# A change to a kernel

A Trainium2 kernel in raw Bass. Each change is traced through the code before it is run; then its result is given, and at the end why.

## The inputs

From the reference program:

~~~python
D_MODEL = 1024
BATCH = 1
SEQ = 512
DEPTH = 2
N_MIXERS = 2
N_A = (DEPTH + 1) // 2
N_B = DEPTH // 2
MLA_HEADS = 16
MLA_Q_RANK = 512
MLA_KV_RANK = 256
MLA_NOPE = 64
MLA_ROPE = 32
MLA_V = 64
MLA_IN = MLA_Q_RANK + MLA_KV_RANK + MLA_ROPE
DSA_HEADS = 16
DSA_KV_HEADS = 4
DSA_GROUP = DSA_HEADS // DSA_KV_HEADS
DSA_HEAD_DIM = 64
IDX_HEADS = 8
IDX_DIM = 64
TOPK_MAX = 256
DSA_IN = (DSA_HEADS * DSA_HEAD_DIM + 2 * DSA_KV_HEADS * DSA_HEAD_DIM
          + IDX_HEADS * IDX_DIM + IDX_DIM + IDX_HEADS)
MEM_LEN = 256
XA_HEADS = 4
XA_HEAD_DIM = D_MODEL // XA_HEADS
FFN_HIDDEN = -(-8 * D_MODEL // (3 * 256)) * 256
REL_BUCKETS = 32
REL_MAX_DIST = 128
Q_BLOCK = 128
ROPE_BASE = 10000.0
LN_EPS = 1e-5
RMS_EPS = 1e-6
ALPHA = (2 * DEPTH) ** 0.25
BETA = (8 * DEPTH) ** -0.25
gather_rows = jax.vmap(lambda table, idx: table[idx])
DEPTH_2 = 1
ATTN_W = D_MODEL // 2
N_ATTN_HEADS = 8
HEAD_DIM = ATTN_W // N_ATTN_HEADS
POOL_W = D_MODEL - ATTN_W
D_FF = 2816
CONV_W = 3
def setup_inputs(seed=0):
    out = dict(first_inputs(seed))
    for name, value in second_inputs(seed + 1).items():
        if name != "x":
            out[name + "_2"] = value
    return out
def setup_inputs(seed=0):
    import zlib
    import numpy as np
    out = dict(_drawn_inputs(seed))
    spreads = {}
    factors = {'mla_q_norm': 8.0,
     'mla_kv_norm': 8.0,
     'norm1_g_2': 8.0,
     'norm2_g_2': 8.0,
     'pool_scale_2': 3.237,
     'ffn_conv_b_2': 8.0,
     'final_g_2': 2.878}
    for name, (base, spread) in spreads.items():
        noise = np.random.default_rng([zlib.crc32(name.encode()), seed]).standard_normal(out[name].shape)
        drawn = base * np.exp(spread * noise) if base else spread * noise
        out[name] = __import__('jax').numpy.asarray(drawn.astype(out[name].dtype))
    for name, factor in factors.items():
        out[name] = (out[name] * factor).astype(out[name].dtype)
    return out
~~~

## The kernel

This version passes the check below. Parts that the changes do not touch are left out, as marked.

~~~python
from contextlib import ExitStack
import numpy as np
import concourse.bass as bass
from concourse import mybir
ALU = mybir.AluOpType
ACT = mybir.ActivationFunctionType
F32 = mybir.dt.float32
F32R = mybir.dt.float32r
BF16 = mybir.dt.bfloat16
I32 = mybir.dt.int32
P = 128
S, D, MEM = 512, 1024, 256
DC = D // P
NQ = S // P
DEPTH = 2
ALPHA = (2 * DEPTH) ** 0.25
LN_EPS, RMS_EPS = 1e-5, 1e-6
QRANK, KVRANK, NOPE, ROPE, HEADS = 512, 256, 64, 32, 16
MLA_SCALE = (NOPE + ROPE) ** -0.5
FF = 2816
FC = FF // P
TOPK = 128
BUCKETS, REL_MAX = 32, 128
IDXH = 8
# ... lines 25 to 27 left out
TAKEN = -3.0e38
UW = 2048
# ... lines 30 to 39 left out
UNIT0, TILE0, UNITS, TILES = {}, {}, {}, {}
_u, _t = 0, 4
for _name, _nu, _nt in STAGES:
    UNIT0[_name], TILE0[_name], UNITS[_name], TILES[_name] = _u, _t, _nu, _nt
# ... lines 44 to 46 left out
LOADED = []
# ... lines 48 to 52 left out
FILL0 = {n: 8 * i for i, n in enumerate(FILLS)}
LNS = [f"ln{i}" for i in range(6)]
# ... lines 55 to 71 stand in the diff
_c = 0
for _name, _n in (("ln_g", 48), ("ln_b", 48), ("q_norm", 4), ("kv_norm", 2), ("norm1", 8), ("norm2", 8), ("final", 8)):
    COLS[_name] = _c
# ... lines 75 to 77 left out
    COLS[_name] = _c
    _c += _n
COLS["conv_w0"], COLS["conv_w1"], COLS["conv_w2"] = 256, 300, 384
K_ID, K_PERM, K_ONES, K_CM, K_CNT = 0, 128, 256, 384, 896
K_FREQ, K_THR = 960, 961
K_SEL = 968
K_FOLD = 1224
# ... lines 85 to 114 left out
def build_program(nc, A, consts, out):
    ctx = ExitStack()
    with ctx:
        def sem(name):
            return ctx.enter_context(nc.semaphore(name))
# ... lines 120 to 131 left out
        RAW = keep("RAW", [P, 2, UW])
        WH = keep("WH", [P, 2, UW], F32R)
        WL = keep("WL", [P, 2, UW], F32R)
        XT = keep("XT", [P, DC, S])
        COL = keep("COL", [P, 432])
        KC = keep("KC", [P, K_N])
        MODC = keep("MODC", [P, 48])
        MODP = keep("MODP", [P, 24, 4])
        CA = keep("CA", [P, 8])
        G1 = keep("G1", [P, 8])
        G2 = keep("G2", [P, 8])
        EPS = keep("EPS", [P, 4])
        BF = keep("BF", [P, 1])
        MX = keep("MX", [P, 4])
        NM = keep("NM", [P, 4])
# ... lines 147 to 151 left out
        XH = keep("XH", [P, DC, S], F32R)
        XL = keep("XL", [P, DC, S], F32R)
# ... lines 154 to 158 left out
        ONES = KC[:, K_ONES:K_ONES + P]
        FOLD = KC[:, K_FOLD:K_FOLD + 32]
# ... lines 161 to 163 left out
        ZB = at("ZB", [P, DC, S], arena)
        SQ = at("SQ", [P, 4, S], arena + 16 * KB)
        SQ2 = [SQ, at("SQ2", [P, 4, S], arena + 28 * KB)]
# ... lines 167 to 170 left out
        SG = at("SG", [P, 2, S], arena + 88 * KB)
        HF = at("HF", [P, 2, S], arena + 92 * KB)
# ... lines 173 to 250 left out
        bank = [ctx.enter_context(nc.psum_tensor(f"bank{i}", [P, 512], F32)) for i in range(8)]
        w_loaded = [sem("w_loaded0"), sem("w_loaded1")]
        slot_cleared = sem("slot_cleared")
        w_hi = sem("w_hi")
        w_split = sem("w_split")
        tile_ready = sem("tile_ready")
        tile_free = sem("tile_free")
        unit_used = sem("unit_used")
        y_ready = sem("y_ready")
        y_free = sem("y_free")
# ... lines 261 to 265 left out
        tap_done = sem("tap_done")
        conv_acc = sem("conv_acc")
# ... lines 268 to 335 left out
        mod_step = sem("mod_step")
        mod_mm = sem("mod_mm")
        mod_out = sem("mod_out")
# ... lines 339 to 341 left out
        pool_dve = sem("pool_dve")
# ... lines 343 to 348 stand in the diff
        gate_squared = sem("gate_squared")
        gate_summed = sem("gate_summed")
        half_var = sem("half_var")
        half_std = sem("half_std")
        half_scaled = sem("half_scaled")
        half_affine = sem("half_affine")
        half_hi = sem("half_hi")
        half_split = sem("half_split")
# ... lines 357 to 363 left out
        MOD_N = 48 // DEPTH
        KV_CHUNKS = {3: (0, 1), 4: (2, 3), 5: (4, 5), 6: (6,), 7: (7,)}
        MOD_S = 11
        BOFF = [0, 128, 384, 768]
# ... lines 368 to 373 left out
            return bank[(2 if name[:2] == "xa" else 4) + i % 2]
# ... lines 375 to 380 stand in the diff
            return ap.bitcast(F32)
# ... lines 382 to 441 left out
        for layer in range(DEPTH):
# ... lines 443 to 559 left out
        def next_lo(dve, name, i, j):
            u = UNIT0[name] + 2
            if isinstance(i, int) and u + i >= N_UNITS:
                return
            split_lo(dve, u + i, (UNIT0[name] + j) % 2)
        @block.tensor
        def _(pe):
# ... lines 567 to 587 left out
            def xpairs(hi=XH, lo=XL, nch=DC, c0=0):
                return [(hi[:, c0 + c, :], lo[:, c0 + c, :]) for c in range(nch)]
# ... lines 590 to 642 left out
            def half_squares(name, h):
                to = bank[5 + 2 * h][:, HALF[h]]
                for c in range(DC):
                    pe.wait_ge(half_squared, 8 * RANK[name, h] + c + 1)
                    mm = nc.tensor.matmul(to, ONES, half_square(c, h), start=(c == 0), stop=(c == DC - 1))
                mm.then_inc(half_var, 1)
# ... lines 649 to 654 left out
            def in_halves(name, xs, fill, amid=None):
                t = TILE0[name]
                slots = [(UNIT0[name] + u) % 2 for u in range(2)]
                for h in range(2):
                    for u in range(2):
                        if h == 0:
                            wait_unit(name, u)
                            for k in range(2):
# ... lines 663 to 672 stand in the diff
                                to = bank[(t + 2 * u + k) % 4][:, HALF[h]]
                                for m, (a, b) in enumerate(((wh, xh), (wh, xl), (wl, xh))):
                                    mm = nc.tensor.matmul(to, a, b, start=(c == 0 and m == 0),
# ... lines 676 to 681 stand in the diff
                pe.wait_ge(z_summed, SUMMED[int(name[2:])])
                nc.tensor.matmul(mean_bank[:, :], ONES, ZS[:, :], start=True, stop=False)
# ... lines 684 to 691 left out
            def memory_turn(layer):
                def behind(i, j):
# ... lines 694 to 696 left out
                    for c in range(DC):
# ... lines 698 to 700 left out
# ... lines 701 to 710 stand in the diff
# ... lines 711 to 901 left out
            def down_stage(f):
# ... lines 903 to 925 left out
# ... lines 926 to 941 stand in the diff
                for k in range(NQ):
                    t = tiles0 + k
# ... lines 944 to 950 stand in the diff
            tile_start(t)
            three(bank[t % 4][0:72, :], wcols(slot, 72, 0, 72), xpairs()).then_inc(tile_ready, 1)
# ... lines 953 to 1037 left out
            attention("dsa", 1, 16, dsa_logits, head_av("dsa", dsa_values), dsa_o_free, dsa_staged)
# ... lines 1039 to 1046 stand in the diff
            tile_start(t)
            three(bank[t % 4][:, :], wcols(slot, P, 0, P), xpairs()).then_inc(tile_ready, 1)
# ... lines 1049 to 1060 left out
            pe.wait_ge(tile_free, TILE0["fox_o"])
# ... lines 1062 to 1091 left out
        def _(act):
# ... lines 1093 to 1107 left out
            def after_unit(name, i, j, tiles_through):
                next_hi(act, name, i, j, tile_ready, tiles_through)
# ... lines 1110 to 1259 left out
            def ln(idx, var_bank, hi=True, then=None, later=False, amid=None):
                def col(what):
# ... lines 1262 to 1269 stand in the diff
                r = RSTD[:, HALF[h]]
                act.wait_ge(half_var, RANK[name, h] + 1)
                eps = 0 if name[0] == "l" else 1
                nc.scalar.activation(r, bank[5 + 2 * h][:, HALF[h]], ACT.Ln, bias=EPS[:, eps:eps + 1]).then_inc(half_std, 1)
                act.wait_ge(half_std, 2 * RANK[name, h] + 1)
                nc.scalar.activation(r, r, ACT.Exp, scale=-0.5).then_inc(half_std, 1)
            def half_shift(name, h, cs=range(DC)):
                idx = int(name[2:]) if name[0] == "l" else None
                for c in cs:
                    if idx is not None:
                        dst, g, b = XT, COLS["ln_g"] + 8 * idx + c, COLS["ln_b"] + 8 * idx + c
                        gain, offset = COL[:, g:g + 1], COL[:, b:b + 1]
                    else:
                        dst, b = ZB, (0 if name == "rms1" else 24) + c
                        gain, offset = (G1 if name == "rms1" else G2)[:, c:c + 1], MODC[:, b:b + 1]
                    act.wait_ge(half_scaled, 8 * RANK[name, h] + c + 1)
# ... lines 1286 to 1296 stand in the diff
                    act.wait_ge(mod_step, m * MOD_S - 3)
                act.dma_start(MB[:, :, :], mod_wv[:, :, bass.ds(m * P, P)]).then_inc(mod_loaded, 16)
# ... lines 1299 to 1338 left out
            def hidden(f):
                name = f"ffn_in{f}"
                def unit(i, j):
                    if f < DEPTH and not (isinstance(i, int) and i == 1):
                        mod_load(i + (MOD_N * f + 2))
# ... lines 1344 to 1369 stand in the diff
                for i in range(2):
# ... lines 1371 to 1373 left out
                down = f"ffn_down{f}"
# ... lines 1375 to 1470 left out
            def rms(name, ready, var_bank, gain, offset, hi, before=None):
# ... lines 1472 to 1489 stand in the diff
                    t = TILE0["fox_u"] + 2 * i + k
# ... lines 1491 to 1526 left out
            for g in range(4):
                act.wait_ge(tile_free, TILE0["fox_pool"] + g + 1)
# ... lines 1529 to 1539 stand in the diff
                else:
                    act.wait_ge(tile_free, TILE0["fox_o"] + DC)
# ... lines 1542 to 1551 left out
        def _(dve):
# ... lines 1553 to 1698 left out
            def proj_units(stage, gain=None, split_last=True, between=None):
                def unit(i, j):
                    for k in range(2):
                        t = i * 2 + (TILE0[stage] + k)
                        b = bank[(TILE0[stage] + 2 * j + k) % 4]
                        c = bass.ds(i * 2 + k, 1)
                        dve.wait_ge(tile_ready, t + 1)
                        if stage in ("xa_o0", "xa_o1", "fox_o") and (i, k) == (3, 1):
                            for h, cols in enumerate(HALF):
                                last = DC - 1
                                if gain is None:
                                    ins = nc.vector.scalar_tensor_tensor(
                                        out=ZB[:, last, cols], in0=XT[:, last, cols], scalar=ALPHA, in1=b[:, cols],
                                        op0=ALU.mult, op1=ALU.add)
                                else:
                                    ins = nc.vector.scalar_tensor_tensor(
                                        out=XT[:, last, cols], in0=b[:, cols], scalar=MODC[:, gain + last:gain + last + 1],
                                        in1=XT[:, last, cols], op0=ALU.mult, op1=ALU.add)
                                ins.then_inc(tile_free if h else half_in, 1)
                        elif gain is None:
                            nc.vector.scalar_tensor_tensor(out=ZB[:, c, :], in0=XT[:, c, :], scalar=ALPHA, in1=b[:, :],
                                                           op0=ALU.mult, op1=ALU.add).then_inc(tile_free, 1)
                        else:
                            nc.vector.scalar_tensor_tensor(out=XT[:, c, :], in0=b[:, :],
                                                           scalar=MODC[:, bass.ds(i * 2 + (gain + k), 1)], in1=XT[:, c, :],
                                                           op0=ALU.mult, op1=ALU.add).then_inc(tile_free, 1)
                    if split_last or not (isinstance(i, int) and i == 3):
                        next_lo(dve, stage, i, j)
                for i in range(4):
                    if between is not None:
                        between(i)
                    unit(i, i)
            def norm(name, src, mean_bank, ready, last_lo=None):
                k = NORM_I[name]
                if mean_bank is not None:
                    dve.wait_ge(mean_ready, k + 1)
                    for c in range(DC):
                        dve.wait_ge(*ready(c))
                        nc.vector.tensor_tensor(ZB[:, c, :], ZB[:, c, :], mean_bank[:, :], ALU.subtract).then_inc(centred, 1)
                    last_lo()
# ... lines 1739 to 1751 stand in the diff
# ... lines 1752 to 1755 left out
            def half_finish(name, h, src, out):
                dve.wait_ge(half_std, 2 * RANK[name, h] + 2)
                half_scale(name, h, src, 0)
                half_scale(name, h, src, 1)
                for c in range(DC):
# ... lines 1761 to 1771 stand in the diff
                nc.vector.tensor_tensor(XL[:, tile, :], src[:, tile, :], f32(XH[:, tile, :]),
                                        ALU.subtract).then_inc(x_split, 1)
# ... lines 1774 to 1799 left out
            def cross_attention(layer, stage):
# ... lines 1801 to 1817 left out
# ... lines 1818 to 1829 stand in the diff
                def unit(i, j):
# ... lines 1831 to 1856 stand in the diff
                    nc.vector.tensor_tensor(HL[:, bass.ds(i, 1), :], HF[:, j, :], f32(HH[:, bass.ds(i, 1), :]),
                                            ALU.subtract).then_inc(hid_split, 1)
# ... lines 1859 to 1865 left out
                down = f"ffn_down{f}"
                next_lo(dve, down, 0, 0)
# ... lines 1868 to 1873 stand in the diff
                        for h, cols in enumerate(HALF):
                            nc.vector.scalar_tensor_tensor(out=ZB[:, c, cols], in0=XT[:, c, cols], scalar=ALPHA,
                                                           in1=bank[c][:, cols], op0=ALU.mult,
                                                           op1=ALU.add).then_inc(y_free if h else half_in, 1)
# ... lines 1878 to 1897 stand in the diff
# ... lines 1898 to 1982 left out
# ... lines 1983 to 2001 stand in the diff
# ... lines 2002 to 2016 left out
                dve.wait_ge(tile_free, TILE0["fox_u"] + g + 1)
# ... lines 2018 to 2046 left out
            for g in range(4):
                dve.wait_ge(x_hi, x_hi0("fox_o") + g + 1)
# ... lines 2049 to 2056 stand in the diff
        @block.gpsimd
        def _(pool):
# ... lines 2059 to 2080 left out
            def mean_sum(idx, tile):
                for c in range(1, MEAN_TILES[idx]):
# ... lines 2083 to 2085 left out
                    nc.gpsimd.tensor_tensor(ZS[:, :], ZB[:, 0, :] if c == 1 else ZS[:, :], ZB[:, c, :],
                                            ALU.add).then_inc(z_summed, 1)
            def half_highs(name, h, src):
# ... lines 2089 to 2094 stand in the diff
                mean_sum(idx, lambda c: (y_free, DC * f + c + 1))
            def cross_attention(layer):
# ... lines 2097 to 2101 left out
                for c in range(1, DC):
                    pool.wait_ge(squared, 8 * k + c + 1)
                    if c > 1:
                        pool.wait_ge(sq_summed, 8 * k + c)
# ... lines 2106 to 2116 stand in the diff
            pool.dma_start(PI[:, :], A["positions"].broadcast_to((P, S))).then_inc(rel_in, 16)
# ... lines 2118 to 2160 left out
            def dsa_group(g):
                for i in range(16):
# ... lines 2163 to 2165 left out
                    cols = slice(BOFF[qb], BOFF[qb] + w)
# ... lines 2167 to 2169 left out
                dsa_group(g)
# ... lines 2171 to 2186 stand in the diff
            pool.wait_ge(gates_set, 2)
# ... lines 2188 to 2197 left out
            for c in range(1, DC - 1):
                pool.wait_ge(gate_squared, c + 1)
                if c > 1:
# ... lines 2201 to 2206 stand in the diff
        "dsa_w_in", "dsa_w_o", "xa_w_q", "xa_w_kv", "xa_w_o", "ffn_w_in", "ffn_w_down", "ln_g", "ln_b", "c_2", "mod_w_2",
        "mod_b_2", "norm1_g_2", "norm2_g_2", "w_in_2", "b_f_2", "pool_w_2", "pool_scale_2", "w_out_2", "ffn_up_2",
        "ffn_conv_w_2", "ffn_conv_b_2", "ffn_down_2", "final_g_2"]
# ... lines 2210 to 2225 left out
~~~

## The check

Each version is built for the chip and then run in the instruction-level simulator with its race detector on. The run must end, and the outputs must be finite and agree with the reference within bounds. A version can fail by a data race, a semaphore race, a deadlock, NaN or inf, wrong values, a read of memory that it has not written, or a refusal by the build. The simulator fills memory that was never written with NaN and refuses most reads of bytes that still belong to an earlier tile.

## Change 1, to the kernel above

~~~diff
--- before.py
+++ after.py
@@ -55,17 +55,13 @@
 NORM_I = {"ln0": 0, "ln3": 1, "rms3": 2}
 HALF = [slice(0, S // 2), slice(S // 2, S)]
 CHAINS = [(n, h) for n in ("ln1", "ln2", "ln4") for h in range(2)]
-CHAINS += [("ln5", 0), ("ln5", 1), ("rms1", 0), ("rms1", 1), ("rms2", 0), ("rms2", 1)]
+CHAINS += [("ln5", 0), ("rms1", 0), ("ln5", 1), ("rms1", 1), ("rms2", 0), ("rms2", 1)]
 CENTRED = {p: i for i, p in enumerate([p for p in CHAINS if p[0][0] == "l"])}
 SPLIT = {p: i for i, p in enumerate([p for p in CHAINS if p[0] != "ln5"])}
 RANK = {p: i for i, p in enumerate(CHAINS)}
 def affine_step(name, h, c):
-    first = 8 * RANK["ln5", 0]
-    if (name, h) == ("ln5", 1):
-        return first + (9 + c if c < 2 else 17 + c)
-    if (name, h) == ("rms1", 0):
-        return first + 11 + c
     return 8 * RANK[name, h] + c + 1
+X_SQUARES = {"pool": (0, 1, 3, 5, 7), "dve": (2, 4, 6)}
 MEAN_TILES = [6 if n in ("ln2", "ln5") else 7 for n in LNS]
 SUMMED = [sum(m - 1 for m in MEAN_TILES[:i + 1]) for i in range(6)]
 COLS = {}
@@ -343,6 +339,15 @@
         pool_hi = sem("pool_hi")
         pool_split = sem("pool_split")
         half_in = sem("half_in")
+        w_part = sem("w_part")
+        w_upper = sem("w_upper")
+        zb_squared_pool = sem("zb_squared_pool")
+        zb_squared_act = sem("zb_squared_act")
+        x_squared = {"pool": sem("x_squared_pool"), "dve": sem("x_squared_dve")}
+        half_tile = sem("half_tile")
+        tap_half = sem("tap_half")
+        conv_half = sem("conv_half")
+        hid_ready = sem("hid_ready")
         half_mean = sem("half_mean")
         half_centred = sem("half_centred")
         half_squared = sem("half_squared")
@@ -375,6 +380,10 @@
         def head_rows(hh):
             return slice(64 * (hh % 2), 64 * (hh % 2) + 64)
         EVEN0 = {"mla_o": 1, "fox_o": 1 + HEADS // 2}
+        W_HALF = [slice(0, UW // 2), slice(UW // 2, UW)]
+        SHARED = {"ln1": UNIT0["xa_o0"] + 5, "ln2": UNIT0["ffn_down0"] + 12,
+                  "ln4": UNIT0["xa_o1"] + 5, "ln5": UNIT0["ffn_down1"] + 12}
+        SHARED_N = {n: k + 1 for k, n in enumerate(SHARED)}
         def half_square(c, h):
             return SQ2[c // 4][:, c % 4, HALF[h]]
         def f32(ap):
@@ -663,10 +672,10 @@
                                 tile_start(t + 2 * u + k)
                         w = [wcols(slots[u], 256, P * k, P * k + P) for k in range(2)]
                         for c in range(DC):
+                            if amid is not None:
+                                amid(h, u, c)
                             if u == 0:
                                 pe.wait_ge(half_split, 8 * SPLIT[fill, h] + c + 1)
-                            if amid is not None and (h, u, c) == (0, 1, 4):
-                                amid()
                             xh, xl = xs[c][0][:, HALF[h]], xs[c][1][:, HALF[h]]
                             for k in range(2):
                                 wh, wl = w[k][c]
@@ -676,6 +685,8 @@
                                                           stop=(c == DC - 1 and m == 2))
                                 if h == 1 and c == DC - 1:
                                     mm.then_inc(tile_ready, 1)
+                                elif name == "ffn_in2" and c == DC - 1:
+                                    mm.then_inc(half_tile, 1)
             def row_means(name, rows_ready, mean_bank):
                 k = NORM_I[name]
                 sem_z, last = rows_ready
@@ -701,10 +712,41 @@
                         if c % 2:
                             mm.then_inc(m_turned, 1)
                 return behind
-            def half_norm(name, rows_ready):
+            def second_squares(name):
+                def amid(h, u, c):
+                    if (h, u, c) == (0, 1, 2):
+                        if name == "ln2":
+                            pe.wait_ge(mod_out, 1)
+                        half_squares(name, 1)
+                return amid
+            def mod_sums(f):
+                pe.wait_ge(mod_step, MOD_S * MOD_N * (f + 1))
+                for b in range(4):
+                    mm = nc.tensor.matmul(bank[7][32 * b:32 * b + 32, 0:MOD_N], FOLD, MODP[:, :, b], start=True, stop=True)
+                mm.then_inc(mod_mm, 1)
+            def half_norm(name, rows_ready, f=None):
                 half_means(name, rows_ready)
-                for h in range(2):
-                    half_squares(name, h)
+                if f is not None:
+                    mod_sums(f)
+                half_squares(name, 0)
+            def late_squares():
+                to = bank[7][:, HALF[1]]
+                pe.wait_ge(mod_out, 2)
+                for c in range(DC):
+                    if c < 2:
+                        pe.wait_ge(zb_squared_pool, c + 1)
+                    else:
+                        pe.wait_ge(zb_squared_act, c - 1)
+                    mm = nc.tensor.matmul(to, ONES, half_square(c, 1), start=(c == 0), stop=(c == DC - 1))
+                mm.then_inc(half_var, 1)
+            def x_squares(h):
+                to = bank[5 + 2 * h][:, HALF[h]]
+                for c in range(DC):
+                    for by, cs in X_SQUARES.items():
+                        if c in cs:
+                            pe.wait_ge(x_squared[by], len(cs) * h + cs.index(c) + 1)
+                    mm = nc.tensor.matmul(to, ONES, half_square(c, h), start=(c == 0), stop=(c == DC - 1))
+                mm.then_inc(half_var, 1)
             def attention(name, groups, heads, logits, av, o_free, staged):
                 steps = 4 * heads
                 s0 = STEP0[name]
@@ -926,16 +968,10 @@
                 unit(9, 9, False, False)
                 unit(10, 10, False, True)
             def feed_forward(f, fill, norm):
-                wide_stage(f"ffn_in{f}", xpairs(), fill, halves=True)
+                wide_stage(f"ffn_in{f}", xpairs(), fill, halves=True, amid=second_squares(fill) if f < DEPTH else None)
                 down_stage(f)
                 if norm[0] == "l":
-                    half_norm(norm, (y_free, DC * f + DC))
-                    pe.wait_ge(mod_step, MOD_S * MOD_N * (f + 1))
-                    pe.wait_ge(half_centred, 8 * CENTRED[norm, 0] + 8)
-                    for b in range(4):
-                        mm = nc.tensor.matmul(bank[4][32 * b:32 * b + 32, 0:MOD_N], FOLD, MODP[:, :, b],
-                                              start=True, stop=True)
-                    mm.then_inc(mod_mm, 1)
+                    half_norm(norm, (y_free, DC * f + DC), f)
             cross_attention(0, "mla_o")
             feed_forward(0, "ln1", "ln2")
             def row_tiles(tiles0, cols, n):
@@ -944,7 +980,7 @@
                     tile_start(t)
                     x = [(XH[:, c, P * k:P * k + P], XL[:, c, P * k:P * k + P]) for c in range(DC)]
                     three(bank[t % 4][:, 0:n], cols, x, weights_first=False).then_inc(tile_ready, 1)
-            wide_stage("dsa_qi", xpairs(), "ln2", halves=True)
+            wide_stage("dsa_qi", xpairs(), "ln2", halves=True, amid=second_squares("ln2"))
             wait_unit("dsa_ki", 0)
             slot = UNIT0["dsa_ki"] % 2
             t = TILE0["dsa_ki"]
@@ -1039,8 +1075,13 @@
             wide_stage("dsa_o", xpairs(), "dsa_o", behind=memory_turn(1))
             cross_attention(1, "dsa_o")
             feed_forward(1, "ln4", "ln5")
-            half_squares("rms1", 0)
-            wide_stage("fox_u", xpairs(), "rms1", halves=True, amid=lambda: half_squares("rms1", 1))
+            def fox_amid(h, u, c):
+                if (h, u, c) == (0, 0, 7):
+                    late_squares()
+                elif (h, u, c) == (1, 0, 0):
+                    x_squares(1)
+            x_squares(0)
+            wide_stage("fox_u", xpairs(), "rms1", halves=True, amid=fox_amid)
             wait_unit("fox_f", 0)
             slot = UNIT0["fox_f"] % 2
             t = TILE0["fox_f"]
@@ -1262,8 +1303,8 @@
                     return lambda c: COL[:, bass.ds(c + (COLS[what] + 8 * idx), 1)]
                 return norm(f"ln{idx}", lambda c: (centred, 8 * NORM_I[f"ln{idx}"] + c + 1), var_bank, col("ln_g"), col("ln_b"), True, hi,
                             ZB, then, later, amid=amid)
-            def half_squared_by_act(name, h):
-                for c in range(DC):
+            def half_squared_by_act(name, h, cs=range(DC)):
+                for c in cs:
                     act.wait_ge(half_centred, 8 * CENTRED[name, h] + c + 1)
                     nc.scalar.activation(half_square(c, h), ZB[:, c, HALF[h]], ACT.Square).then_inc(half_squared, 1)
             def half_deviation(name, h):
@@ -1286,11 +1327,18 @@
                     nc.scalar.activation(dst[:, c, HALF[h]], ZB[:, c, HALF[h]], ACT.Identity, scale=gain,
                                          bias=offset).then_inc(half_affine, 1)
             def half_ln(name):
-                for h in range(2):
-                    half_squared_by_act(name, h)
-                for h in range(2):
-                    half_deviation(name, h)
-                    half_shift(name, h)
+                half_squared_by_act(name, 0)
+                half_squared_by_act(name, 1, (0,))
+                half_deviation(name, 0)
+                half_squared_by_act(name, 1, (1,))
+                half_shift(name, 0)
+                half_squared_by_act(name, 1, range(2, DC))
+                half_deviation(name, 1)
+                half_shift(name, 1)
+            def late_squared(cs):
+                for c in cs:
+                    act.wait_ge(half_centred, 8 * CENTRED["ln5", 1] + c + 1)
+                    nc.scalar.activation(half_square(c, 1), ZB[:, c, HALF[1]], ACT.Square).then_inc(zb_squared_act, 1)
             mod_wv = A["mod_w_2"][0].rearrange("(c p) n -> p c n", p=P)
             def mod_load(m):
                 if not isinstance(m, int) or m > 0:
@@ -1344,26 +1392,35 @@
                     b0, b1 = bank[(TILE0[name] + 2 * j) % 4], bank[(TILE0[name] + 2 * j + 1) % 4]
                     t = i * 2 + TILE0[name]
                     early = isinstance(i, int) and i < 2
-                    if early:
+                    if early and f < 2:
                         after_unit(name, i, j, t + 2)
-                        if f < DEPTH and i == 1:
+                        if i == 1:
                             mod_load(i + (MOD_N * f + 2))
-                    act.wait_ge(tile_ready, t + 1)
+                    def first_taps(cols, ready, done):
+                        for n, b in enumerate((b0, b1)):
+                            act.wait_ge(*ready(n))
+                            w2, cb = COLS["conv_w2"] + FC * n, COLS["conv_b"] + FC * n
+                            nc.scalar.activation((SG, HF)[n][:, j, cols], b[:, cols], ACT.Identity,
+                                                 scale=COL[:, bass.ds(i + w2, 1)],
+                                                 bias=COL[:, bass.ds(i + cb, 1)]).then_inc(done, 1)
+                    if f < 2:
+                        act.wait_ge(tile_ready, t + 1)
+                    elif early:
+                        first_taps(HALF[0], lambda n: (half_tile, 2 * i + n + 1), tap_half)
                     if f < 2:
                         nc.scalar.activation(SG[:, j, :], b0[:, :], ACT.Silu).then_inc(silu_done, 1)
                     else:
-                        for n, b in enumerate((b0, b1)):
-                            if n:
-                                act.wait_ge(tile_ready, t + 2)
-                            w2, cb = COLS["conv_w2"] + FC * n, COLS["conv_b"] + FC * n
-                            nc.scalar.activation((SG, HF)[n][:, j, :], b[:, :], ACT.Identity,
-                                                 scale=COL[:, bass.ds(i + w2, 1)],
-                                                 bias=COL[:, bass.ds(i + cb, 1)]).then_inc(tap_done, 1)
-                        act.wait_ge(conv_acc, i * 4 + 2)
+                        first_taps(HALF[1] if early else slice(0, S), lambda n: (tile_ready, t + n + 1), tap_done)
+                        if early:
+                            after_unit(name, i, j, t + 2)
+                        act.wait_ge(conv_acc, i * 3 + 2)
                         nc.scalar.activation(SG[:, j, :], SG[:, j, :], ACT.Silu).then_inc(silu_done, 1)
                     if f < 2 and not early:
                         after_unit(name, i, j, t + 2)
-                    act.wait_ge(tile_free, t + 2)
+                    if f < 2:
+                        act.wait_ge(tile_free, t + 2)
+                    else:
+                        act.wait_ge(hid_ready, i + 1)
                     copy(HH[:, bass.ds(i, 1), :], HF[:, j, :]).then_inc(hid_hi, 1)
                     if f == 2 and not early:
                         after_unit(name, i, j, t + 2)
@@ -1472,18 +1529,17 @@
                 norm(name, ready, var_bank, lambda c: gain[:, c:c + 1],
                      None if offset is None else (lambda c: offset[:, c:c + 1]), False, hi, XT, before=before)
             next_hi(act, "ffn_down1", 10, 10, y_ready, 2 * DC)
-            for h in range(2):
-                half_squared_by_act("ln5", h)
+            half_squared_by_act("ln5", 0)
             half_deviation("ln5", 0)
             half_shift("ln5", 0)
-            half_deviation("ln5", 1)
-            half_shift("ln5", 1, range(2))
+            late_squared((2, 3, 4))
             half_deviation("rms1", 0)
             act.wait_ge(mod_out, 4)
             half_shift("rms1", 0)
-            half_shift("ln5", 1, range(2, DC))
-            half_deviation("rms1", 1)
-            half_shift("rms1", 1)
+            late_squared((5, 6, 7))
+            for name in ("ln5", "rms1"):
+                half_deviation(name, 1)
+                half_shift(name, 1)
             for i in range(2):
                 after_unit("fox_u", i, i, TILE0["fox_u"] + 2 * i + 2)
                 for k in range(2):
@@ -1529,11 +1585,14 @@
                 copy(XH[:, 4 + g, :], UF[:, g, :]).then_inc(x_hi, 1)
             after_unit("fox_pool", 0, 0, TILE0["fox_pool"] + 4)
             attention("fox", 1, 8, None, head_hi)
+            def gate_square(c):
+                act.wait_ge(tile_free, TILE0["fox_o"] + c + 1)
+                nc.scalar.activation(SQ2[c // 4][:, c % 4, :], XT[:, c, :], ACT.Square).then_inc(gate_squared, 1)
             for i in range(4):
-                after_unit("fox_o", i, i, TILE0["fox_o"] + 2 * i + 2)
-                for c in range(2 * i, min(2 * i + 2, DC - 1)):
-                    act.wait_ge(tile_free, TILE0["fox_o"] + c + 1)
-                    nc.scalar.activation(SQ2[c // 4][:, c % 4, :], XT[:, c, :], ACT.Square).then_inc(gate_squared, 1)
+                gate_square(2 * i)
+                if i < 3:
+                    after_unit("fox_o", i, i, TILE0["fox_o"] + 2 * i + 2)
+                    gate_square(2 * i + 1)
             for h in range(2):
                 if h == 0:
                     act.wait_ge(half_in, 5)
@@ -1739,13 +1798,18 @@
                 dve.wait_ge(std_done, 2 * k + 4)
                 for c in range(DC):
                     nc.vector.tensor_tensor(ZB[:, c, :], src[:, c, :], RSTD[:, :], ALU.mult).then_inc(scaled, 1)
-            def half_centre(name, ready):
-                for h in range(2):
-                    dve.wait_ge(half_mean, CENTRED[name, h] + 1)
-                    for c in range(DC):
-                        dve.wait_ge(*ready(c))
-                        z = ZB[:, c, HALF[h]]
-                        nc.vector.tensor_tensor(z, z, bank[4 + 2 * h][:, HALF[h]], ALU.subtract).then_inc(half_centred, 1)
+            def half_centre(name, ready, h, cs=range(DC)):
+                dve.wait_ge(half_mean, CENTRED[name, h] + 1)
+                for c in cs:
+                    dve.wait_ge(*ready(c))
+                    z = ZB[:, c, HALF[h]]
+                    nc.vector.tensor_tensor(z, z, bank[4 + 2 * h][:, HALF[h]], ALU.subtract).then_inc(half_centred, 1)
+            def shared_lo(name):
+                u, cols = SHARED[name], W_HALF[0]
+                dve.wait_ge(w_hi, u + 1)
+                dve.wait_ge(w_part, SHARED_N[name])
+                nc.vector.tensor_tensor(WL[:, u % 2, cols], RAW[:, u % 2, cols], f32(WH[:, u % 2, cols]),
+                                        ALU.subtract).then_inc(w_split, 1)
             def half_scale(name, h, src, c):
                 nc.vector.tensor_tensor(ZB[:, c, HALF[h]], src[:, c, HALF[h]], RSTD[:, HALF[h]],
                                         ALU.mult).then_inc(half_scaled, 1)
@@ -1761,11 +1825,15 @@
                     if c + 2 < DC:
                         half_scale(name, h, src, c + 2)
                     half_low(name, h, out, c)
-            def half_ln(name, ready, last_lo):
-                half_centre(name, ready)
-                last_lo()
-                for h in range(2):
-                    half_finish(name, h, ZB, XT)
+            def half_ln(name, ready, then=None):
+                half_centre(name, ready, 0)
+                shared_lo(name)
+                half_centre(name, ready, 1, range(4))
+                if then is not None:
+                    then()
+                half_finish(name, 0, ZB, XT)
+                half_centre(name, ready, 1, range(4, DC))
+                half_finish(name, 1, ZB, XT)
             def low(fill, src, c):
                 dve.wait_ge(x_hi, c + (x_hi0(fill) + 1))
                 tile = bass.ds(c, 1)
@@ -1818,12 +1886,12 @@
                 o = f"xa_o{layer}"
                 proj_units(o, split_last=False,
                            between=lambda i: mod_products(MOD_N * layer + i - 2, i - 2) if i >= 2 else None)
-                half_ln(f"ln{3 * layer + 1}", lambda c: (tile_free, TILE0[o] + c + 1), lambda: next_lo(dve, o, 3, 3))
+                half_ln(f"ln{3 * layer + 1}", lambda c: (tile_free, TILE0[o] + c + 1))
             def mod_columns(f):
                 m = slice(MOD_N * f, MOD_N * f + MOD_N)
                 b = COLS["mod_b"]
                 dve.wait_ge(mod_mm, f + 1)
-                nc.vector.tensor_tensor(MODC[:, m], bank[4][:, 0:MOD_N], COL[:, b + MOD_N * f:b + MOD_N * f + MOD_N],
+                nc.vector.tensor_tensor(MODC[:, m], bank[7][:, 0:MOD_N], COL[:, b + MOD_N * f:b + MOD_N * f + MOD_N],
                                         ALU.add).then_inc(mod_out, 1)
             def hidden(f):
                 name = f"ffn_in{f}"
@@ -1831,26 +1899,37 @@
                     b0, b1 = bank[(TILE0[name] + 2 * j) % 4], bank[(TILE0[name] + 2 * j + 1) % 4]
                     t = i * 2 + TILE0[name]
                     early = isinstance(i, int) and i < 2
-                    if early:
+                    if early and f < 2:
                         next_lo(dve, name, i, j)
                     if f < 2:
                         dve.wait_ge(tile_ready, t + 2)
                         dve.wait_ge(silu_done, i + (FC * f + 1))
                         nc.vector.tensor_tensor(HF[:, j, :], SG[:, j, :], b1[:, :], ALU.mult).then_inc(tile_free, 2)
                     else:
+                        def taps(n, b, first, last, done, acc, final):
+                            y = (SG, HF)[n]
+                            dve.wait_ge(done, i * 2 + (n + 1))
+                            for m, tap in enumerate(("conv_w1", "conv_w0")):
+                                s = max(first, m + 1)
+                                if m:
+                                    dve.wait_ge(*acc(n))
+                                nc.vector.scalar_tensor_tensor(
+                                    out=y[:, j, s:last], in0=b[:, s - m - 1:last - m - 1],
+                                    scalar=COL[:, bass.ds(i + (COLS[tap] + FC * n), 1)],
+                                    in1=y[:, j, s:last], op0=ALU.mult, op1=ALU.add).then_inc(*final(n, m))
+                        if early:
+                            for n, b in enumerate((b0, b1)):
+                                taps(n, b, 0, S // 2, tap_half, lambda n: (conv_half, i * 4 + 2 * n + 1),
+                                     lambda n, m: (conv_half, 1))
+                            dve.wait_ge(conv_half, i * 4 + 4)
                         for n, b in enumerate((b0, b1)):
-                            y = (SG, HF)[n]
-                            dve.wait_ge(tap_done, i * 2 + (n + 1))
-                            for m, tap in enumerate(("conv_w1", "conv_w0")):
-                                s = m + 1
-                                if m:
-                                    dve.wait_ge(conv_acc, i * 4 + (2 * n + 1))
-                                nc.vector.scalar_tensor_tensor(
-                                    out=y[:, j, s:S], in0=b[:, 0:S - s], scalar=COL[:, bass.ds(i + (COLS[tap] + FC * n), 1)],
-                                    in1=y[:, j, s:S], op0=ALU.mult, op1=ALU.add).then_inc(conv_acc, 1)
+                            taps(n, b, S // 2 if early else 0, S, tap_done, lambda n: (conv_acc, i * 3 + (2 * n + 1)),
+                                 lambda n, m: (tile_free, 2) if n and m else (conv_acc, 1))
+                        if early:
+                            next_lo(dve, name, i, j)
                         dve.wait_ge(silu_done, i + (FC * f + 1))
-                        dve.wait_ge(conv_acc, i * 4 + 4)
-                        nc.vector.tensor_tensor(HF[:, j, :], SG[:, j, :], HF[:, j, :], ALU.mult).then_inc(tile_free, 2)
+                        dve.wait_ge(tile_free, t + 2)
+                        nc.vector.tensor_tensor(HF[:, j, :], SG[:, j, :], HF[:, j, :], ALU.mult).then_inc(hid_ready, 1)
                     if f < 2 and not early:
                         next_lo(dve, name, i, j)
                     dve.wait_ge(hid_hi, i + (FC * f + 1))
@@ -1868,6 +1947,7 @@
                 with dve.Fori(0, 4) as pair:
                     for j in range(2):
                         next_lo(dve, down, pair * 2 + (1 + j), 1 + j)
+                opening = UNIT0[down] + 11
                 for c in range(DC):
                     dve.wait_ge(y_ready, DC * f + c + 1)
                     if f < 2 and c == DC - 1:
@@ -1878,20 +1958,19 @@
                     elif f < 2:
                         nc.vector.scalar_tensor_tensor(out=ZB[:, c, :], in0=XT[:, c, :], scalar=ALPHA, in1=bank[c][:, :],
                                                        op0=ALU.mult, op1=ALU.add).then_inc(y_free, 1)
+                        if c < 4:
+                            cols = slice(UW // 4 * c, UW // 4 * c + UW // 4)
+                            dve.wait_ge(w_hi, opening + 1)
+                            ins = nc.vector.tensor_tensor(WL[:, opening % 2, cols], RAW[:, opening % 2, cols],
+                                                          f32(WH[:, opening % 2, cols]), ALU.subtract)
+                            if c == 3:
+                                ins.then_inc(w_split, 1)
                     else:
                         nc.vector.scalar_tensor_tensor(out=XT[:, c, :], in0=bank[c][:, :], scalar=MODC[:, 40 + c:41 + c],
                                                        in1=XT[:, c, :], op0=ALU.mult, op1=ALU.add).then_inc(y_free, 1)
-                next_lo(dve, down, 9, 9)
-            def ln_down(idx, f):
-                name = f"ln{idx}"
-                half_centre(name, lambda c: (y_free, DC * f + c + 1))
             cross_attention(0, "mla_o")
             hidden(0)
-            ln_down(2, 0)
-            next_lo(dve, "ffn_down0", 10, 10)
-            half_finish("ln2", 0, ZB, XT)
-            mod_columns(0)
-            half_finish("ln2", 1, ZB, XT)
+            half_ln("ln2", lambda c: (y_free, c + 1), lambda: mod_columns(0))
             for i in range(2):
                 next_lo(dve, "dsa_qi", i, i)
             next_lo(dve, "dsa_ki", 0, 0)
@@ -1983,19 +2062,33 @@
             lows("dsa_o", QD)
             cross_attention(1, "dsa_o")
             hidden(1)
-            ln_down(5, 1)
+            def rows5(c):
+                return y_free, DC + c + 1
+            def x_square(h, c):
+                dve.wait_ge(half_affine, affine_step("ln5", h, c))
+                x = XT[:, c, HALF[h]]
+                nc.vector.tensor_tensor(half_square(c, h), x, x, ALU.mult).then_inc(x_squared["dve"], 1)
+            half_centre("ln5", rows5, 0)
+            shared_lo("ln5")
+            half_centre("ln5", rows5, 1, range(2))
             mod_columns(1)
             dve.wait_ge(mod_out, 2)
             for k, (gain, sc, g) in enumerate(((G1, 8, "norm1"), (G2, 32, "norm2"))):
                 nc.vector.scalar_tensor_tensor(out=gain[:, :], in0=MODC[:, sc:sc + 8], scalar=1.0,
                                                in1=COL[:, COLS[g]:COLS[g] + 8], op0=ALU.add, op1=ALU.mult).then_inc(mod_out, 1)
-            next_lo(dve, "ffn_down1", 10, 10)
-            for h in range(2):
-                dve.wait_ge(half_std, 2 * RANK["ln5", h] + 2)
-                for c in range(DC):
-                    half_scale("ln5", h, ZB, c)
-            for h in range(2):
-                half_finish("rms1", h, XT, ZB)
+            dve.wait_ge(half_std, 2 * RANK["ln5", 0] + 2)
+            for c in range(DC):
+                half_scale("ln5", 0, ZB, c)
+            for c, more in zip(X_SQUARES["dve"], ((), (2, 3), (4, 5, 6, 7))):
+                x_square(0, c)
+                half_centre("ln5", rows5, 1, more)
+            half_finish("rms1", 0, XT, ZB)
+            dve.wait_ge(half_std, 2 * RANK["ln5", 1] + 2)
+            for c in range(DC):
+                half_scale("ln5", 1, ZB, c)
+            for c in X_SQUARES["dve"]:
+                x_square(1, c)
+            half_finish("rms1", 1, XT, ZB)
             for i in range(2):
                 next_lo(dve, "fox_u", i, i)
             next_lo(dve, "fox_f", 0, 0)
@@ -2049,8 +2142,16 @@
                 nc.vector.tensor_tensor(XL[:, 4 + g, :], UF[:, g, :], f32(XH[:, 4 + g, :]), ALU.subtract).then_inc(x_split, 1)
             next_lo(dve, "fox_pool", 0, 0)
             attention("fox", 1, 8, 0.125, lambda g, i: cm(i % 4), head_lo("fox_o", x_hi0("fox_o") + 4))
-            proj_units("fox_o", gain=16)
-            for h in range(2):
+            proj_units("fox_o", gain=16, split_last=False)
+            u = UNIT0["fox_o"] + 5
+            for h, cols in enumerate(W_HALF):
+                if h == 0:
+                    dve.wait_ge(w_upper, 1)
+                else:
+                    dve.wait_ge(w_hi, u + 1)
+                ins = nc.vector.tensor_tensor(WL[:, u % 2, cols], RAW[:, u % 2, cols], f32(WH[:, u % 2, cols]), ALU.subtract)
+                if h:
+                    ins.then_inc(w_split, 1)
                 half_finish("rms2", h, XT, ZB)
             hidden(2)
             norm("rms3", XT, None, None)
@@ -2089,6 +2190,11 @@
                 for c in range(DC):
                     pool.wait_ge(half_affine, affine_step(name, h, c))
                     nc.gpsimd.tensor_copy(XH[:, c, HALF[h]], src[:, c, HALF[h]]).then_inc(half_hi, 1)
+            def shared_lo(name):
+                u, cols = SHARED[name], W_HALF[1]
+                pool.wait_ge(w_hi, u + 1)
+                nc.gpsimd.tensor_tensor(WL[:, u % 2, cols], RAW[:, u % 2, cols], f32(WH[:, u % 2, cols]),
+                                        ALU.subtract).then_inc(w_part, 1)
             def proj_sum(idx, stage):
                 mean_sum(idx, lambda c: (tile_free, TILE0[stage] + c + 1))
             def down_sum(idx, f):
@@ -2106,11 +2212,13 @@
                     nc.gpsimd.tensor_tensor(ZS[:, :], SQ[:, 0, :] if c == 1 else ZS[:, :], SQ[:, c % 4, :],
                                             ALU.add).then_inc(sq_summed, 2 if c == 1 else 1)
                 proj_sum(3 * layer + 1, f"xa_o{layer}")
+                shared_lo(f"ln{3 * layer + 1}")
                 for h in range(2):
                     half_highs(f"ln{3 * layer + 1}", h, XT)
             pool.wait_ge(av_done, STEP0["mla"] + 64)
             cross_attention(0)
             down_sum(2, 0)
+            shared_lo("ln2")
             for h in range(2):
                 half_highs("ln2", h, XT)
             pool.wait_ge(y_free, DC)
@@ -2171,16 +2279,17 @@
             pool.wait_ge(av_done, STEP0["dsa"] + 64)
             cross_attention(1)
             down_sum(5, 1)
-            def rms1_squares(h, cs):
-                for c in cs:
+            shared_lo("ln5")
+            for c in range(2):
+                pool.wait_ge(half_centred, 8 * CENTRED["ln5", 1] + c + 1)
+                z = ZB[:, c, HALF[1]]
+                nc.gpsimd.tensor_tensor(half_square(c, 1), z, z, ALU.mult).then_inc(zb_squared_pool, 1)
+            for h in range(2):
+                for c in X_SQUARES["pool"]:
                     pool.wait_ge(half_affine, affine_step("ln5", h, c))
                     x = XT[:, c, HALF[h]]
-                    nc.gpsimd.tensor_tensor(half_square(c, h), x, x, ALU.mult).then_inc(half_squared, 1)
-            rms1_squares(0, range(DC))
-            rms1_squares(1, range(2))
-            half_highs("rms1", 0, ZB)
-            rms1_squares(1, range(2, DC))
-            half_highs("rms1", 1, ZB)
+                    nc.gpsimd.tensor_tensor(half_square(c, h), x, x, ALU.mult).then_inc(x_squared["pool"], 1)
+                half_highs("rms1", h, ZB)
             pool.wait_ge(y_free, 2 * DC)
             for g in (GQ, GK):
                 nc.gpsimd.memset(g[:, :, :], 0.0).then_inc(gates_set, 1)
@@ -2201,6 +2310,12 @@
                     pool.wait_ge(gate_summed, c - 1)
                 nc.gpsimd.tensor_tensor(ZS[:, :], SQ2[0][:, 0, :] if c == 1 else ZS[:, :], SQ2[c // 4][:, c % 4, :],
                                         ALU.add).then_inc(gate_summed, 1)
+            u = UNIT0["fox_o"] + 5
+            pool.wait_ge(w_loaded[u % 2], LOADED[u])
+            pool.wait_ge(tile_ready, TILE0["fox_o"] + DC)
+            pool.wait_ge(w_hi, u)
+            for cols, done in zip(W_HALF, (w_upper, w_hi)):
+                nc.gpsimd.tensor_copy(WH[:, u % 2, cols], RAW[:, u % 2, cols]).then_inc(done, 1)
             for h in range(2):
                 half_highs("rms2", h, ZB)
 _INS = ["x", "mem", "positions", "rel_bias", "mla_w_in", "mla_q_norm", "mla_w_uq", "mla_kv_norm", "mla_w_ukv", "mla_w_o",
~~~

### Trace

1. The diff in order:
- `CHAINS` puts (rms1,0) before (ln5,1); `affine_step` becomes uniform; `X_SQUARES` is new.
- Nine semaphores are added, with `W_HALF`, `SHARED` and `SHARED_N`.
- `in_halves`: `amid(h,u,c)` runs at each c, and ffn_in2 gains `half_tile` at the end of h=0.
- PE: `second_squares`, `mod_sums` (bank 7 instead of 4), `late_squares`, `x_squares`, `fox_amid`.
- ACT: half squares are interleaved; `late_squared`; `first_taps` by halves for ffn_in2; `hid_ready`; `gate_square`.
- DVE: `half_centre` per half, `shared_lo`, `taps`, the opening low part of the ffn_down+11 unit, a new ln5/rms1 sequence, and fox_o lows in halves.
- Pool: upper halves of WL, ZB and XT squares, and the WH copy for the fox_o+5 unit.

2. Chain counters. RANK is ln1 0,1; ln2 2,3; ln4 4,5; (ln5,0)=6; (rms1,0)=7; (ln5,1)=8; (rms1,1)=9; rms2 10,11. Does PE raise `half_var` in that order? `half_squares(ln5,0)` gives 7, `x_squares(0)` 8, `late_squares` 9 at (0,0,7), `x_squares(1)` 10 at (1,0,0). ACT waits for RANK+1 in the same order. DVE scales ln5,0; rms1,0; ln5,1; rms1,1, so `half_scaled` and `half_affine` agree with 8*RANK+c+1.

3. Can the ln5/rms1 sequence deadlock? `late_squares` needs `zb_squared_act` 6, which ACT raises after `half_shift("rms1", 0)`. That shift needs DVE `half_finish("rms1", 0)`, which needs `half_std` from `half_var` 8, that is `x_squares(0)`, issued before fox_u. DVE centres c=2..7 of half 1 before that finish. Pool's two ZB squares need only `half_centred` for c=0,1, raised early. PE reaches (0,0,7) after splits 1..7 of rms1,0, which need nothing from `late_squares`. The chain is acyclic.

4. Bank 7. `mod_sums` writes columns 0:24 and the variance of half 1 writes 256:512. `second_squares` waits `mod_out` 1 for ln2 and `late_squares` waits `mod_out` 2, both raised by DVE `mod_columns` after its read of `bank[7][:, 0:MOD_N]`. The columns are disjoint, so these waits keep PE off a bank that DVE is reading. DVE reaches `mod_columns(0)` after centring half 1 to c=3, and `mod_sums` waits only on products made earlier. The body of `half_means` is left out, so its own wait on the last y cannot be read here.

5. Square buffers. Does `x_square(0,c)` overwrite ZB squares that PE still reads? It waits `half_affine` of ln5,0, which follows `half_std`, which follows `half_var` 7, PE's last read. Half 1 runs the same way through 9. Closed.

6. Weight lows. ffn_down+11 replaces `next_lo(dve, down, 9, 9)` (UNIT0+2+9), and `SHARED` +12 replaces index 10; xa_o+5 replaces index 3. DVE waits `w_part` 1..4 before its `w_split`, so the count stays one per unit. For fox_o+5 Pool waits `w_hi >= u`, then raises it to u+1; DVE takes the upper part after `w_upper` and the lower after `w_hi` u+1. Both halves of WH are written before being read.

7. Counters of ffn_in2. For unit i, `conv_acc` gains three: n=0 gives 3i+1 and 3i+2, n=1 m=0 gives 3i+3, and n=1 m=1 goes to `tile_free` by 2. The acc waits 3i+1 and 3i+3 and ACT's wait 3i+2 fit. In early units `conv_half` gains four: waits 4i+1, 4i+3, 4i+4. The first part covers s..255 reading b 0..254; the second covers 256..511 reading b from 255 (m=0) or 254 (m=1). The values are sound.

8. Now the banks in ffn_in2. PE in `in_halves` runs h=0 for u=0,1, then h=1 for u=0,1, with `to = bank[(t + 2 * u + k) % 4][:, HALF[h]]`. Writing T for TILE0, unit 0 uses banks T%4 and (T+1)%4 in both halves, and unit 1 the other two. `half_tile` is raised after h=0: 1, 2 for u=0 and 3, 4 for u=1. The old form raised only `tile_ready`, at h=1 c=7, so no reader touched a bank until PE had finished both column halves.

9. The new readers. ACT for i=0 runs `first_taps(HALF[0], lambda n: (half_tile, 2 * i + n + 1), tap_half)`, reading `b0[:, 0:256]` once `half_tile` is 1. DVE then reads the same columns after `tap_half`. Meanwhile PE's h=1 u=0 writes `b0[:, 256:512]` through 24 matmuls (8 c, 3 products) per bank. Does anything hold PE at h=1? `wait_unit` and `tile_start` stand only under `h == 0`; ffn_in2 passes `amid=None`; the remaining wait is `half_split` for (rms2,1) at u=0. Nothing makes PE wait for `tap_half` or `conv_half`, and nothing makes ACT wait for `tile_ready` in this part.

10. Could `half_split` serialise them? It comes from DVE `half_finish("rms2", 1)`, ahead of `hidden(2)` on DVE, while ACT enters `hidden(2)` once its rms2 shifts are done. PE may start h=1 at c=0 when split 1 arrives, and its c=6, c=7 matmuls come after the last splits, just as ACT starts the taps. For i=1 it is plainer: ACT and DVE take half 0 of unit 1 after unit 0, gated by `half_tile` 3 and 4, already reached, while PE is in h=1 u=1 writing those banks and waiting on no split at all.

11. Do disjoint columns make this safe? The Trainium skill's PSUM page says they do not: two engines on one bank and 32-partition quadrant at once raise PSUM_COLLISION, also at disjoint columns of the bank, and the chip does not stall either side. All 128 partitions are in use on both sides. The guard must be by bank, and here there is none between PE's half 1 writes and the half 0 reads.

12. Weighing. Chain counts, the deadlock question, weight lows and tap arithmetic close. What remains is the unordered PE write and ACT/DVE read of one PSUM bank in units 0 and 1 of ffn_in2, allowed on every schedule and likely to overlap in unit 1. The bytes are disjoint, so values alone would not show it; a detector that guards banks should. The forecast is a PSUM bank conflict.

Verdict before the run: it fails with a data race (chance of passing: 25 in 100).

### Result

The version failed with a data race.

~~~text
PsumBankConflict: PSUM bank conflict (core 0): Activation READ(bank1) and the earlier PE WRITE(bank1) both use PSUM bank 1, partitions 0-31, and nothing orders them: the earlier instruction is PE instruction #14820 and engine Activation is only synchronized with PE instructions through #14756.
Prior Instruction I-12143 :  PE Matmult wait:S[half_split]>=75 out=[dt.float32@bank1_set+256:[[512, 128], [1, 256]]] in=[dt.float32r@XH_68_set+1280:[[4096, 128], [1, 256]], dt.float32r@WH_50_set+2560:[[4096, 128], [1, 128]]] start_tensor_calc=False stop_tensor_calc=False tile_size=(128, 128) tile_position=(0, 0) 
Current Instruction I-15820 : ACT Activation wait:S[half_tile]>=1 out=[dt.float32@SG_77_set:[[1024, 128], [1, 256]]] in=[dt.float32@bank1_set:[[512, 128], [1, 256]], dt.float32@COL_53_set+132:[[432, 128], [1, 1]], dt.float32@COL_53_set+384:[[432, 128], [1, 1]], 0] func=ActivationFunctionType.Identity  update:S[tap_half]++1
~~~

## Trying a fix

Step 9 found this fault: PE's `bank1_set+256` matmul, under `half_split` 75, is the half 1 write, and Activation's `bank1_set` read under `half_tile` 1 is `first_taps`. PE #14820 lies beyond #14756. PE's half 1 must wait for `conv_half`, keeping the early taps.

~~~diff
--- before.py
+++ after.py
@@ -671,4 +671,6 @@
                             for k in range(2):
                                 tile_start(t + 2 * u + k)
+                        elif name == "ffn_in2":
+                            pe.wait_ge(conv_half, 4 * u + 4)
                         w = [wcols(slots[u], 256, P * k, P * k + P) for k in range(2)]
                         for c in range(DC):
~~~

`conv_half` 4 and 8 follow every half 0 tap of units 0 and 1, including ACT's through `tap_half`. ACT's half 1 read follows `tile_ready`, so it also follows DVE's half 0 reads. The new risk is a deadlock: DVE's taps need only half 0 tiles, and unit 1 needs unit 0 finished, which no later PE work blocks. A fault hidden in the left-out tail remains possible; passing is likely. Chance of passing: 82 in 100.

The patched version passed the check.

The run confirms that the check accepts the half 0 taps once PE waits for `conv_half`; the patched version was not run on a chip. The patch cures the fault: PE's half 1 writes to each unit's banks now follow the half 0 reads of that unit. It gives up their overlap with those taps. Unit 1's wait for 8 also holds PE behind ACT's and DVE's work on unit 0. Mending at the readers would mean waiting for `tile_ready`. No run tested the waits for 4 and 8 separately. The argument against a deadlock also rests on `next_hi` and `split_lo`, whose bodies are left out; only the passing run bears it out.

## Why change 1 failed

The Trainium skill's PSUM page gives the deciding rule: guard by bank and quadrant, since disjoint columns still collide. Before the change, ACT waited for `act.wait_ge(tile_ready, t + 1)`, raised at h=1, c=7, and DVE followed through `tap_done`. A chip would be harmed too when the accesses overlap in time: a PSUM_COLLISION error, and mostly wrong data for the reader.

The trace in hindsight. The forecast was right. Steps 8, 9 and 11 decided it: the early `half_tile`, the missing wait, and the bank rule. One count is false: step 1 says nine semaphores, but the diff adds ten, since `x_squared` holds two. Step 6 names the halves of the fox_o+5 unit after the semaphore: `w_upper` covers `W_HALF[0]`, columns 0:1024. Recounted and holding: RANK 6 to 9, `conv_acc` at three per unit, 24 matmuls per bank and half. The failing run names unit 0, ACT against PE; unit 1, which step 10 calls plainer, and the DVE reads were not reported separately. The write it names is c=2 of half 1, since 75 is 8 * 9 + 3, and not one of the c=6 and c=7 matmuls that step 10 takes for unit 0. Step 12's remark that values alone would not show the fault does not hold on a chip, where a colliding read mostly returns wrong data although the columns are disjoint. Step 10 rests on left-out lines for when ACT enters `hidden(2)`, and step 4 leaves the body of `half_means` open. The patched version leaves the chain, bank 7 and square-buffer changes alone and passes, which settles step 4's doubt for the simulator only. It keeps the early taps but orders them before PE's half 1 of the same unit, so it does not test the overlap of step 10.

To carry over. When a consumer is moved to start on one column half of a PSUM tile, check whether the producer still writes the other half of the same bank in the same 32-partition quadrants: disjoint columns do not separate two engines there. Either the consumer's wait must cover the last write there, or the producer must wait for the early reads before it writes on, or the two halves must lie in different banks.
